# Expert gate and up weights packed into one DRAM array and fetched with one DMA per expert, with the weight-ready semaphore counts to match

A Trainium2 kernel in raw Bass, reviewed for correctness before it was run.

## The reference

~~~python
import math
import jax, jax.numpy as jnp
from jax import lax
import numpy as np
D_MODEL = 1024
BATCH = 1
SEQ = 256
DEPTH = 2
CTX_LEN = 256
GRID_W = 64
Q_BLOCK = 128
ROPE_BASE = 10000.0
NORM_EPS = 1e-6
MLA_HEADS = 8
MLA_NOPE = 64
MLA_ROPE = 32
MLA_V = 64
Q_LORA = 256
KV_LORA = 128
MLA_WIDTH = MLA_HEADS * MLA_V
CONV_CH = 512
CONV_WIDTH = 31
DIFF_HEADS = 4
DIFF_HD = 64
DIFF_WIDTH = DIFF_HEADS * 2 * DIFF_HD
N_BRANCH = 3
IN_SPLITS = (Q_LORA, KV_LORA, MLA_ROPE, 2 * CONV_CH, DIFF_WIDTH, DIFF_WIDTH, DIFF_WIDTH, N_BRANCH * D_MODEL)
IN_COLS = Q_LORA + KV_LORA + MLA_ROPE + 2 * CONV_CH + 3 * DIFF_WIDTH + N_BRANCH * D_MODEL
N_GROUPS = 4
EXPERTS_PER_GROUP = 8
N_EXPERTS = N_GROUPS * EXPERTS_PER_GROUP
TOP_K_IN_GROUP = 2
EXPERT_FF = 256
kernel_name = 'hybrid_mla_conformer_diffattn_hmoe_block'
def rms_norm(x, g):
    xf = x.astype(jnp.float32)
    y = xf * lax.rsqrt(jnp.mean(xf * xf, axis=-1, keepdims=True) + NORM_EPS)
    return (y * g.astype(jnp.float32)).astype(x.dtype)
def layer_norm(x, g, b):
    xf = x.astype(jnp.float32)
    mu = jnp.mean(xf, axis=-1, keepdims=True)
    var = jnp.mean(jnp.square(xf - mu), axis=-1, keepdims=True)
    y = (xf - mu) * lax.rsqrt(var + NORM_EPS) * g.astype(jnp.float32) + b.astype(jnp.float32)
    return y.astype(x.dtype)
def split_cols(p):
    idx = np.cumsum(np.array(IN_SPLITS))[:-1].tolist()
    return jnp.split(p, idx, axis=-1)
def rope_tables(row, col, rot_dim):
    n = rot_dim // 4
    inv = ROPE_BASE ** (-jnp.arange(n, dtype=jnp.float32) / n)
    ang = jnp.concatenate([row[:, None] * inv, col[:, None] * inv], axis=-1)
    return jnp.cos(ang), jnp.sin(ang)
def rope_2d(x, rope):
    cos, sin = rope
    half = x.shape[-1] // 2
    shape = (x.shape[1],) + (1,) * (x.ndim - 3) + (half,)
    cos = cos.reshape(shape)
    sin = sin.reshape(shape)
    x1, x2 = x[..., :half], x[..., half:]
    return jnp.concatenate([x1 * cos - x2 * sin, x1 * sin + x2 * cos], axis=-1).astype(x.dtype)
def attend(q, k, v, scale):
    s = jnp.einsum('bqhd,bkhd->bhqk', q, k).astype(jnp.float32) * scale
    p = jax.nn.softmax(s, axis=-1).astype(v.dtype)
    return jnp.einsum('bhqk,bkhe->bqhe', p, v)
def diff_attend(q, k, v, lam, scale):
    s = jnp.einsum('bqhmd,bkhmd->bhmqk', q, k).astype(jnp.float32) * scale
    p = jax.nn.softmax(s, axis=-1)
    p = p[:, :, 0] - lam * p[:, :, 1]
    return jnp.einsum('bhqk,bkhe->bqhe', p.astype(v.dtype), v)
def sweep_query_blocks(fn, q):
    b, s = q.shape[:2]
    nb = s // Q_BLOCK
    qb = jnp.moveaxis(q.reshape(b, nb, Q_BLOCK, *q.shape[2:]), 1, 0)
    out = jnp.moveaxis(lax.map(fn, qb), 0, 1)
    return out.reshape(b, s, *out.shape[3:])
def mla_qkv(c_q, c_kv, k_r, q_norm_g, w_uq, kv_norm_g, w_ukv, rope):
    b, s = c_q.shape[:2]
    q = (rms_norm(c_q, q_norm_g) @ w_uq).reshape(b, s, MLA_HEADS, MLA_NOPE + MLA_ROPE)
    kv = (rms_norm(c_kv, kv_norm_g) @ w_ukv).reshape(b, s, MLA_HEADS, MLA_NOPE + MLA_V)
    q_nope, q_rope = q[..., :MLA_NOPE], q[..., MLA_NOPE:]
    k_nope, v = kv[..., :MLA_NOPE], kv[..., MLA_NOPE:]
    k_r = k_r[:, :, None, :]
    if rope is not None:
        q_rope = rope_2d(q_rope, rope)
        k_r = rope_2d(k_r, rope)
    q = jnp.concatenate([q_nope, q_rope], axis=-1)
    k = jnp.concatenate([k_nope, jnp.broadcast_to(k_r, (b, s, MLA_HEADS, MLA_ROPE))], axis=-1)
    return q, k, v
def diff_qkv(q, k, v, rope):
    b, s = q.shape[:2]
    q = q.reshape(b, s, DIFF_HEADS, 2, DIFF_HD)
    k = k.reshape(b, s, DIFF_HEADS, 2, DIFF_HD)
    v = v.reshape(b, s, DIFF_HEADS, 2 * DIFF_HD)
    if rope is not None:
        q = rope_2d(q, rope)
        k = rope_2d(k, rope)
    return q, k, v
def project_branches(h, w_in, q_norm_g, w_uq, kv_norm_g, w_ukv, rope_a, rope_d):
    cq, ckv, kr, glu, dq, dk, dv, gates = split_cols(h @ w_in)
    qa, ka, va = mla_qkv(cq, ckv, kr, q_norm_g, w_uq, kv_norm_g, w_ukv, rope_a)
    qd, kd, vd = diff_qkv(dq, dk, dv, rope_d)
    return qa, ka, va, qd, kd, vd, glu, gates
def conformer_conv(glu_in, conv_w, conv_b, ln_g, ln_b):
    a, g = jnp.split(glu_in, 2, axis=-1)
    u = a * jax.nn.sigmoid(g)
    pad = CONV_WIDTH // 2
    u = lax.conv_general_dilated(u, conv_w[:, None, :].astype(u.dtype), (1,), [(pad, pad)],
                                 dimension_numbers=('NWC', 'WIO', 'NWC'),
                                 feature_group_count=CONV_CH) + conv_b
    return jax.nn.silu(layer_norm(u, ln_g, ln_b))
def merge_branches(gates, o_mla, o_conv, o_diff, w_o_mla, w_o_conv, w_o_diff, w_out):
    g = jax.nn.sigmoid(gates).reshape(*gates.shape[:-1], N_BRANCH, D_MODEL)
    y = (g[..., 0, :] * (o_mla @ w_o_mla) + g[..., 1, :] * (o_conv @ w_o_conv)
         + g[..., 2, :] * (o_diff @ w_o_diff))
    return y @ w_out
def hier_moe(h, w_rg, b_rg, w_re, b_re, w_gate, w_up, w_down):
    b, t = h.shape[:2]
    g_logits = (h @ w_rg + b_rg).astype(jnp.float32)
    g_prob = jax.nn.softmax(g_logits, axis=-1)
    g_sel = jnp.argmax(g_logits, axis=-1)
    p_g = jnp.take_along_axis(g_prob, g_sel[..., None], axis=-1)
    e_logits = (h @ w_re + b_re).astype(jnp.float32).reshape(b, t, N_GROUPS, EXPERTS_PER_GROUP)
    e_in = jnp.take_along_axis(e_logits, g_sel[..., None, None], axis=-2)[..., 0, :]
    top_v, top_i = lax.top_k(e_in, TOP_K_IN_GROUP)
    w = jax.nn.softmax(top_v, axis=-1) * p_g
    eid = g_sel[..., None] * EXPERTS_PER_GROUP + top_i
    combine = jnp.einsum('btk,btke->bte', w, jax.nn.one_hot(eid, N_EXPERTS, dtype=jnp.float32))
    combine = combine.astype(h.dtype).reshape(b, t, N_GROUPS, EXPERTS_PER_GROUP)
    y = jnp.zeros(h.shape, h.dtype)
    for g in range(N_GROUPS):
        sl = slice(g * EXPERTS_PER_GROUP, (g + 1) * EXPERTS_PER_GROUP)
        a = jnp.einsum('btd,edf->btef', h, w_gate[sl])
        u = jnp.einsum('btd,edf->btef', h, w_up[sl])
        hid = jax.nn.silu(a) * u * combine[:, :, g, :, None]
        y = y + jnp.einsum('btef,efd->btd', hid, w_down[sl])
    return y
def hybrid_layer(xl, xc, c, c_ctx, layer_idx, update_ctx, rope_a, rope_d,
                 w_ada, b_ada, norm1_g, w_in, q_norm_g, w_uq, kv_norm_g, w_ukv,
                 conv_w, conv_b, conv_ln_g, conv_ln_b, lam_q1, lam_k1, lam_q2, lam_k2, diff_subln_g,
                 w_o_mla, w_o_conv, w_o_diff, w_out, norm2_g, w_rg, b_rg, w_re, b_re,
                 w_gate, w_up, w_down):
    b, s = xl.shape[:2]
    lam_init = 0.8 - 0.6 * math.exp(-0.3 * layer_idx)
    scale_a = 1.0 / math.sqrt(MLA_NOPE + MLA_ROPE)
    scale_d = 1.0 / math.sqrt(DIFF_HD)
    sh1_l, sc1_l, g1_l, sh2_l, sc2_l, g2_l = jnp.split((jax.nn.silu(c) @ w_ada + b_ada)[:, None, :], 6, axis=-1)
    sh1_c, sc1_c, g1_c, sh2_c, sc2_c, g2_c = jnp.split((jax.nn.silu(c_ctx) @ w_ada + b_ada)[None, None, :], 6, axis=-1)
    hl = rms_norm(xl, norm1_g) * (1 + sc1_l) + sh1_l
    hc = rms_norm(xc, norm1_g) * (1 + sc1_c) + sh1_c
    qa_c, ka_c, va_c, qd_c, kd_c, vd_c, glu_c, gates_c = project_branches(
        hc, w_in, q_norm_g, w_uq, kv_norm_g, w_ukv, None, None)
    qa_l, ka_l, va_l, qd_l, kd_l, vd_l, glu_l, gates_l = project_branches(
        hl, w_in, q_norm_g, w_uq, kv_norm_g, w_ukv, rope_a, rope_d)
    lf = lambda p: p.astype(jnp.float32)
    lam = (jnp.exp(jnp.sum(lf(lam_q1) * lf(lam_k1))) - jnp.exp(jnp.sum(lf(lam_q2) * lf(lam_k2)))
           + lam_init)
    def diff_post(o):
        return (rms_norm(o, diff_subln_g) * (1.0 - lam_init)).reshape(*o.shape[:2], DIFF_WIDTH)
    ka_all = jnp.concatenate([ka_c, ka_l], axis=1)
    va_all = jnp.concatenate([va_c, va_l], axis=1)
    kd_all = jnp.concatenate([kd_c, kd_l], axis=1)
    vd_all = jnp.concatenate([vd_c, vd_l], axis=1)
    o_mla_l = sweep_query_blocks(lambda qb: attend(qb, ka_all, va_all, scale_a), qa_l).reshape(b, s, MLA_WIDTH)
    o_diff_l = diff_post(sweep_query_blocks(lambda qb: diff_attend(qb, kd_all, vd_all, lam, scale_d), qd_l))
    o_conv_l = conformer_conv(glu_l, conv_w, conv_b, conv_ln_g, conv_ln_b)
    xl_new = xl + g1_l * merge_branches(gates_l, o_mla_l, o_conv_l, o_diff_l, w_o_mla, w_o_conv, w_o_diff, w_out)
    h2 = rms_norm(xl_new, norm2_g) * (1 + sc2_l) + sh2_l
    xl_new = xl_new + g2_l * hier_moe(h2, w_rg, b_rg, w_re, b_re, w_gate, w_up, w_down)
    if update_ctx:
        o_mla_c = attend(qa_c, ka_c, va_c, scale_a).reshape(b, xc.shape[1], MLA_WIDTH)
        o_diff_c = diff_post(diff_attend(qd_c, kd_c, vd_c, lam, scale_d))
        o_conv_c = conformer_conv(glu_c, conv_w, conv_b, conv_ln_g, conv_ln_b)
        xc = xc + g1_c * merge_branches(gates_c, o_mla_c, o_conv_c, o_diff_c, w_o_mla, w_o_conv, w_o_diff, w_out)
        h2c = rms_norm(xc, norm2_g) * (1 + sc2_c) + sh2_c
        xc = xc + g2_c * hier_moe(h2c, w_rg, b_rg, w_re, b_re, w_gate, w_up, w_down)
    return xl_new, xc
def setup_inputs(seed: int = 0) -> dict:
    key = jax.random.key(seed)
    ks = iter(jax.random.split(key, 48))
    f32 = jnp.float32
    def nrm(shape, scale):
        return jax.random.normal(next(ks), shape, f32) * scale
    L, D = DEPTH, D_MODEL
    return {
        'x': nrm((BATCH, SEQ, D), 1.0),
        'c': nrm((BATCH, D), 1.0),
        'ctx': nrm((BATCH, CTX_LEN, D), 1.0),
        'c_ctx': nrm((D,), 1.0),
        'w_ada': nrm((L, D, 6 * D), 0.5 * D ** -0.5),
        'b_ada': nrm((L, 6 * D), 0.02),
        'norm1_g': 1.0 + nrm((L, D), 0.02),
        'w_in': nrm((L, D, IN_COLS), D ** -0.5),
        'q_norm_g': 1.0 + nrm((L, Q_LORA), 0.02),
        'w_uq': nrm((L, Q_LORA, MLA_HEADS * (MLA_NOPE + MLA_ROPE)), Q_LORA ** -0.5),
        'kv_norm_g': 1.0 + nrm((L, KV_LORA), 0.02),
        'w_ukv': nrm((L, KV_LORA, MLA_HEADS * (MLA_NOPE + MLA_V)), KV_LORA ** -0.5),
        'conv_w': nrm((L, CONV_WIDTH, CONV_CH), CONV_WIDTH ** -0.5),
        'conv_b': nrm((L, CONV_CH), 0.02),
        'conv_ln_g': 1.0 + nrm((L, CONV_CH), 0.02),
        'conv_ln_b': nrm((L, CONV_CH), 0.02),
        'lam_q1': nrm((L, DIFF_HD), 0.1),
        'lam_k1': nrm((L, DIFF_HD), 0.1),
        'lam_q2': nrm((L, DIFF_HD), 0.1),
        'lam_k2': nrm((L, DIFF_HD), 0.1),
        'diff_subln_g': 1.0 + nrm((L, 2 * DIFF_HD), 0.02),
        'w_o_mla': nrm((L, MLA_WIDTH, D), MLA_WIDTH ** -0.5),
        'w_o_conv': nrm((L, CONV_CH, D), CONV_CH ** -0.5),
        'w_o_diff': nrm((L, DIFF_WIDTH, D), DIFF_WIDTH ** -0.5),
        'w_out': nrm((L, D, D), D ** -0.5),
        'norm2_g': 1.0 + nrm((L, D), 0.02),
        'w_rg': nrm((L, D, N_GROUPS), D ** -0.5),
        'b_rg': nrm((L, N_GROUPS), 0.01),
        'w_re': nrm((L, D, N_EXPERTS), D ** -0.5),
        'b_re': nrm((L, N_EXPERTS), 0.01),
        'w_gate': nrm((L, N_EXPERTS, D, EXPERT_FF), D ** -0.5),
        'w_up': nrm((L, N_EXPERTS, D, EXPERT_FF), D ** -0.5),
        'w_down': nrm((L, N_EXPERTS, EXPERT_FF, D), EXPERT_FF ** -0.5),
        'final_g': 1.0 + nrm((D,), 0.02),
    }
def reference(x, c, ctx, c_ctx, w_ada, b_ada, norm1_g, w_in, q_norm_g, w_uq, kv_norm_g, w_ukv,
              conv_w, conv_b, conv_ln_g, conv_ln_b, lam_q1, lam_k1, lam_q2, lam_k2, diff_subln_g,
              w_o_mla, w_o_conv, w_o_diff, w_out, norm2_g, w_rg, b_rg, w_re, b_re,
              w_gate, w_up, w_down, final_g):
    s = x.shape[1]
    rows = s // GRID_W
    row = jnp.repeat(jnp.arange(rows, dtype=jnp.float32), GRID_W)
    col = jnp.tile(jnp.arange(GRID_W, dtype=jnp.float32), rows)
    rope_a = rope_tables(row, col, MLA_ROPE)
    rope_d = rope_tables(row, col, DIFF_HD)
    xl, xc = x, ctx
    for l in range(DEPTH):
        xl, xc = hybrid_layer(
            xl, xc, c, c_ctx, l, l < DEPTH - 1, rope_a, rope_d,
            w_ada[l], b_ada[l], norm1_g[l], w_in[l], q_norm_g[l], w_uq[l], kv_norm_g[l], w_ukv[l],
            conv_w[l], conv_b[l], conv_ln_g[l], conv_ln_b[l], lam_q1[l], lam_k1[l], lam_q2[l], lam_k2[l],
            diff_subln_g[l], w_o_mla[l], w_o_conv[l], w_o_diff[l], w_out[l], norm2_g[l],
            w_rg[l], b_rg[l], w_re[l], b_re[l], w_gate[l], w_up[l], w_down[l])
    return rms_norm(xl, final_g)
_drawn_inputs = setup_inputs
def setup_inputs(seed=0):
    import zlib
    import numpy as np
    out = dict(_drawn_inputs(seed))
    spreads = {}
    factors = {'norm1_g': 8.0,
     'q_norm_g': 8.0,
     'kv_norm_g': 8.0,
     'conv_b': 6.884,
     'conv_ln_g': 8.0,
     'conv_ln_b': 6.509,
     'lam_k1': 3.659,
     'lam_q2': 4.686,
     'lam_k2': 8.0,
     'diff_subln_g': 7.001,
     'norm2_g': 3.168,
     'b_rg': 8.0,
     'b_re': 6.344,
     'final_g': 2.843}
    for name, (base, spread) in spreads.items():
        noise = np.random.default_rng([zlib.crc32(name.encode()), seed]).standard_normal(out[name].shape)
        drawn = base * np.exp(spread * noise) if base else spread * noise
        out[name] = __import__('jax').numpy.asarray(drawn.astype(out[name].dtype))
    for name, factor in factors.items():
        out[name] = (out[name] * factor).astype(out[name].dtype)
    return out
~~~

## The kernel before

This version passed the check below.

Parts that the change does not touch are left out, as marked.

~~~python
import math
from contextlib import ExitStack
import numpy as np
import concourse.bass as bass
from concourse import mybir
D = 1024
KD = D // 128
SEQ, CTX = 256, 256
T = CTX + SEQ
DEPTH = 2
GRID_W = 64
ROPE_BASE = 10000.0
EPS = 1e-6
HA, NOPE, ROPE, VA = 8, 64, 32, 64
QL, KVL = 256, 128
CC, CW = 512, 31
HD, DH = 4, 64
NG, EG, FF = 4, 8, 256
NE = NG * EG
CT = CC // 128
PAD = CW // 2
UP = 256 + 2 * PAD
LW = QL + KVL + ROPE
SLOT = 4096
NRING = 3
NADA = 12
OVER = 15
NBLK = 48
SCALE_A = 1.0 / math.sqrt(NOPE + ROPE)
SCALE_D = 1.0 / math.sqrt(DH)
ROUND = 12582912.0
VEC = {}
# ... lines 33 to 37 left out
NV = _at
CON = {}
# ... lines 40 to 43 left out
NC = _at
RCON = {}
# ... lines 46 to 49 left out
NRC = _at
def build(nc, a):
    f32, i32 = mybir.dt.float32, mybir.dt.int32
    ALU, ACT, AX = mybir.AluOpType, mybir.ActivationFunctionType, mybir.AxisListType
    MUL, ADD, SUB = ALU.mult, ALU.add, ALU.subtract
    ctx = ExitStack()
    def sb(name, shape, dt=f32):
        return ctx.enter_context(nc.sbuf_tensor(name, shape, dt))
    def sem(name):
        return ctx.enter_context(nc.semaphore(name))
    def grid(ap, n):
        return ap.rearrange("p (n m) -> p n m", n=n)
    with ctx:
# ... lines 63 to 79 left out
        P = grid(sb("P", [128, 4 * 512])[:, :], 4)
        PT = grid(sb("PT", [128, 2 * 512])[:, :], 2)
# ... lines 82 to 94 left out
        yg = grid(arena[:, 0:8192], 8)
        gu = [ring[:, 0, 0:4096], ring[:, 1, 0:4096], ring[:, 2, 0:4096], arena[:, 8192:12288]]
        m0 = 12288
        xg = grid(arena[:, m0:m0 + 2048], 2)
# ... lines 99 to 114 left out
        bigs = rtile(8 * 128)
        big = [grid(bigs[:, 128 * n_:128 * n_ + 128], 4) for n_ in range(8)]
        col = [rtile(4) for _ in range(10)]
        c32 = [rtile(32) for _ in range(6)]
# ... lines 119 to 126 left out
        PS = [ctx.enter_context(nc.psum_tensor(f"bank{i}", [128, 512], f32)) for i in range(8)]
        WIDE = {"a": (0, 2, 4, 6), "d": (1, 3, 5, 7)}
        NARROW = {"a": (0,), "d": (1,)}
        bank_of = {}
        CAP = [T // 8, SEQ // 8]
        h2d = [nc.dram_tensor(f"h2_{l}", [8 * CAP[l], D], f32).ap() for l in range(2)]
        yd = [nc.dram_tensor(f"y_{l}", [CAP[l] * NBLK, D], f32).ap() for l in range(2)]
        td = [nc.dram_tensor(f"tok_{l}", [CAP[l] * NBLK, 1], i32).ap() for l in range(2)]
# ... lines 135 to 149 left out
        NAMES = ["scaled", "sq_ready", "stat_ready", "recip_ready", "modded", "shifted",
# ... lines 151 to 156 left out
                 "y_full", "y_act", "y_stored0", "y_stored1", "yg_ready0", "yg_ready1", "weights_ready",
                 "ov_w", "ov_icol", "ov_xg", "ov_pe", "ov_act", "ov_dve", "ov_stored"]
        S = [{n: sem(f"{n}_{l}") for n in NAMES} for l in range(DEPTH)]
        rstd = PT[:, 0, :]
# ... lines 161 to 169 left out
        GATES, ALL = KD * KD, KD * KD + 4 * KD
        MERGE = (1, 0, 2)
# ... lines 172 to 211 left out
        assert not more
        unit_no = {u: i for i, u in enumerate(units)}
        first_of_layer1 = unit_no[("glu", 1, 0)]
        def ada_behind(key):
# ... lines 216 to 228 left out
        def _(pe):
# ... lines 230 to 275 left out
            def used(key, b=None):
                b = b or max("ad", key=lambda n_: made[n_])
                unit_end[key] = (b, len(number[b]))
            def column_tile(b, name, w, q0, cols=128, kk=KD, src=None):
# ... lines 280 to 284 left out
            def row_stats(name, parts):
                ps = begin("a", name)
                for c, (src, t) in enumerate(parts):
                    for j, s_ in enumerate(src):
                        last = mm(ps[:, c:c + 1], s_[:, t * 128:t * 128 + 128], ones[:, 0:1],
                                  j == 0, j == len(src) - 1)
# ... lines 291 to 315 left out
            for l in range(DEPTH):
# ... lines 317 to 332 left out
                w = grid(unit(("lora", l, 0))[:, 0:KD * LW], KD)
                for i, (c0, cols, qq) in enumerate(((0, 128, q0), (128, 128, q0), (256, 128, 0), (384, 32, 0))):
                    column_tile("a", ("lora", l, i), lambda k: w[:, k, c0:c0 + cols], qq, cols, KD, h)
                    if i == 0:
# ... lines 337 to 438 left out
                AU, DU = attn_units(l)
# ... lines 440 to 545 left out
                            ps = begin("a", ("h2", l, t, half))
                            for k in range(4):
                                last = nc.tensor.transpose(ps[:, k * 128:k * 128 + 128],
                                                           h[:, 4 * half + k, t * 128:t * 128 + 128], ident)
                            end("a", last)
                h2_turn(range(qt0, qt0 + 2))
                TT = 4 - qt0
                pe.wait_ge(s["mask_ready"], 1)
                ps = begin("d", ("rank", l))
                for j in range(TT):
                    for t in range(j, TT + 1):
                        last = mm(ps[:, t * 32:t * 32 + 32], ones[:, :] if j < t else rcon_at("tri"), big[4][:, j, :],
                                  j == t == 0, (j, t) == (TT - 1, TT))
                end("d", last)
                h2_turn(range(qt0 + 2, 4))
                C = (T - q0) // 8
                all_empty()
                def gather_turn(par, full_sem):
                    for k in range(KD):
                        last = nc.tensor.transpose(PS[2 + par][:, k * C:k * C + C], xg[0:C, par, k * 128:k * 128 + 128],
                                                   ident[0:C, 0:C])
                    last.then_inc(full_sem, 1)
                def up_products(par, slot, full_sem):
                    w = slot.rearrange("p (g k m) -> p g k m", g=2, k=KD)
                    for k in range(KD):
                        for g in range(2):
                            last = mm(PS[4 + par][64 * g:64 * g + C, 0:FF], xgt[:, par, k * C:k * C + C], w[:, g, k, :],
                                      k == 0, k == KD - 1)
                    last.then_inc(full_sem, 1)
                def hidden_turn(par, full_sem):
                    for k in range(2):
                        last = nc.tensor.transpose(PS[0][:, k * C:k * C + C], hid[0:C, par, k * 128:k * 128 + 128],
                                                   ident[0:C, 0:C])
                    last.then_inc(full_sem, 1)
                def down_products(par, slot, full_sem):
                    w = grid(slot, 2)
                    for k in range(2):
                        for n in range(2):
                            last = mm(PS[6 + par][64 * n:64 * n + C, :], hidt[:, par, k * C:k * C + C],
                                      w[:, k, n * 512:n * 512 + 512], k == 0, k == 1)
                    last.then_inc(full_sem, 1)
                def do_turn(j, i):
                    wait_apart(pe, s[f"xg_ready{j % 2}"], i * 32 + 16 * (j // 2 + 1))
                    if not (isinstance(i, int) and 4 * i + j < 2):
                        wait_apart(pe, s["xgt_ready"], i * 4 + j - 1)
                    gather_turn(j % 2, s["xgt_full"])
                def do_up(j, i):
                    pe.wait_ge(s[f"gu_ready{j}"], i * 32 + 32)
                    pe.wait_ge(s["xgt_ready"], i * 4 + j + 1)
                    if not (isinstance(i, int) and 4 * i + j < 2):
                        pe.wait_ge(s["hid_ready"], i * 4 + j - 1)
                    up_products(j % 2, gu[j], s["gu_full"])
                def do_hidden(j, i):
                    wait_apart(pe, s["hid_ready"], i * 4 + j + 1)
                    if not (isinstance(i, int) and 4 * i + j < 1):
                        wait_apart(pe, s["hidt_ready"], i * 4 + j)
                    hidden_turn(j % 2, s["ht_full"])
                def do_down(j, i):
                    pe.wait_ge(s[f"wd_ready{j}"], i * 16 + 16)
                    pe.wait_ge(s["hidt_ready"], i * 4 + j + 1)
                    if not (isinstance(i, int) and 4 * i + j < 2):
                        pe.wait_ge(s["y_act"], i * 4 + j - 1)
                    down_products(j % 2, wd[:, j, :], s["y_full"])
                def group(i, first, last):
                    for j in range(4):
                        do_up(j, i)
                        if not (last and j == 3):
                            jn, inn = (j + 1, i) if j < 3 else (0, i + 1)
                            do_turn(jn, inn)
                        if not (first and j == 0):
                            jp, ip = (j - 1, i) if j > 0 else (3, i - 1)
                            do_down(jp, ip)
                        do_hidden(j, i)
                do_turn(0, 0)
                group(0, True, False)
                with pe.Fori(1, NE // 4 - 1) as i:
                    group(i, False, False)
                group(NE // 4 - 1, False, True)
                do_down(3, NE // 4 - 1)
                nx = pe.value_load(meta[l][0:1, 15:16], min_val=0, max_val=OVER)
                with pe.If(nx > 0):
                    pe.wait_ge(s["y_act"], NE)
                    def extra(j):
                        wait_apart(pe, s["ov_xg"], 16 * j + 16)
                        gather_turn(0, s["ov_pe"])
                        pe.wait_ge(s["ov_w"], 48 * j + 48)
                        pe.wait_ge(s["ov_act"], 3 * j + 1)
                        up_products(0, gu[0], s["ov_pe"])
                        wait_apart(pe, s["ov_dve"], 3 * j + 2)
                        hidden_turn(0, s["ov_pe"])
                        pe.wait_ge(s["ov_dve"], 3 * j + 3)
                        down_products(0, wd[:, 0, :], s["ov_pe"])
                    extra(0)
                    with pe.If(nx > 1):
                        with pe.Fori(1, OVER) as j:
                            with pe.If(nx > j):
                                extra(j)
                pe.wait_ge(s["weights_ready"], 1)
                pe.wait_ge(s["y_act"], NE)
                for t in range(qt0, 4):
                    pe.wait_ge(s[f"yg_ready{(t - qt0) // (TT // 2)}"], 16 * TT)
                    for half in range(2):
                        ps = begin("d", ("mix", l, t, half))
                        for k in range(4):
                            for m in range(2):
                                n = 2 * (t - qt0) + m
                                c = (4 * half + k) * 128
                                last = mm(ps[:, k * 128:k * 128 + 128], yg[:, n, c:c + 128],
                                          bigs[:, 128 * n:128 * n + 128], m == 0, m == 1)
                        end("d", last)
            s = S[1]
            norm_sums(1, "nf", 2, 2, False)
        @block.scalar
        def _(act):
            A, Dn = number["a"], number["d"]
            own = [0]
            def f(out, in_, fn, **kw):
                return nc.scalar.activation(out, in_, fn, **kw)
            eps = small[:, 0:1]
            def take(key):
                act.wait_ge(full["a"], A[key])
                return bank_of[key]
            def ada_raw(key):
                for n in ada_behind(key):
                    ps = take(units[n])
                    give(f(ada_tmp(n), ps[:, :], ACT.Copy))
            def give(ins):
                ins.then_inc(empty["a"], 1)
            def square(s, k, t0, seen):
                if k >= 4:
                    act.wait_ge(s["ssq"], seen + k - 3)
                f(sqt(k)[:, t0 * 128:T], x[:, k, t0 * 128:T], ACT.Square).then_inc(s["sq_ready"], 1)
            def root(key, c0, n, scale, psc=0, done=True):
# ... lines 679 to 690 left out
            BOTH = [(1, 0, CTX), (0, CTX, T)]
# ... lines 692 to 697 left out
            for l in range(DEPTH):
# ... lines 699 to 702 left out
                SEGS = BOTH if l == 0 else BOTH[1:]
# ... lines 704 to 782 left out
                AU, DU = attn_units(l)
# ... lines 784 to 882 left out
                C = NQ // 8
# ... lines 884 to 889 left out
                def gate_tanh(j, i):
                    act.wait_ge(s["gu_full"], i * 4 + j + 1)
                    if not (isinstance(i, int) and 4 * i + j < 2):
                        act.wait_ge(s["hid_ready"], i * 4 + j - 1)
                    f(gt[0:C, j % 2, :], PS[4 + j % 2][0:C, 0:FF], ACT.Tanh, scale=0.5).then_inc(s["gtanh"], 1)
                def y_out(j, i):
                    p = j % 2
# ... lines 897 to 901 left out
                    for n in range(2):
                        act.dma_start(yrow[0:C, bass.ds(i * 4 + j, 1), n * 512:n * 512 + 512],
                                      yy[64 * n:64 * n + C, p:p + 1, 0:512]).then_inc(s[f"y_stored{p}"], 16)
                def group(i, first, last):
# ... lines 906 to 918 left out
                with act.If(nx > 0):
                    act.wait_ge(s["y_stored0"], 32 * NE // 2)
                    def extra(j):
                        act.wait_ge(s["ov_pe"], 4 * j + 1)
                        f(xgt[:, 0, 0:KD * C], PS[2][:, 0:KD * C], ACT.Copy).then_inc(s["ov_act"], 1)
                        act.wait_ge(s["ov_pe"], 4 * j + 2)
                        f(gt[0:C, 0, :], PS[4][0:C, 0:FF], ACT.Tanh, scale=0.5).then_inc(s["ov_act"], 1)
                        act.wait_ge(s["ov_pe"], 4 * j + 4)
                        f(yy[0:64 + C, 0, 0:512], PS[6][0:64 + C, :], ACT.Copy).then_inc(s["ov_act"], 1)
                        act.wait_ge(s["ov_act"], 3 * j + 3)
                        for n in range(2):
                            act.dma_start(yrow[0:C, bass.ds(NE + j, 1), n * 512:n * 512 + 512],
                                          yy[64 * n:64 * n + C, 0:1, 0:512]).then_inc(s["ov_stored"], 16)
                        wait_apart(act, s["ov_stored"], 32 * j + 32)
# ... lines 933 to 942 left out
        def _(dve):
            A, Dn = number["a"], number["d"]
            own = [0]
            V = nc.vector
# ... lines 947 to 960 left out
            def ada_evac(key):
                _, la, u = key
                ps = take(("adaT", la, u))
                give(V.tensor_tensor(ada[la][:, 4 * u:4 * u + 4, :], grid(ps[:, 0:8], 4),
                                     vec_at(la, "b_ada")[:, 4 * u:4 * u + 4].unsqueeze(2).to_broadcast([128, 4, 2]), op=ADD))
            def scales(l, which):
                dve.wait_ge(empty["d"], max(Dn[("adaT", l, u)] for u in {0: (0, 1, 2, 3), 1: (8, 9), 2: (4, 5)}[which]))
# ... lines 968 to 971 left out
                c0 = (KD, 4 * KD)[which]
                g = vec_at(l, ("norm1_g", "norm2_g")[which]).unsqueeze(2).to_broadcast([128, KD, 2])
                ins = stt(mod[l][:, which * KD:which * KD + KD, :], ada[l][:, c0:c0 + KD, :], 1.0, g, ADD, MUL)
                if which == 0:
# ... lines 976 to 989 left out
            BOTH = [(1, 0, CTX), (0, CTX, T)]
# ... lines 991 to 1020 left out
            for l in range(DEPTH):
# ... lines 1022 to 1025 left out
                SEGS = BOTH if l == 0 else BOTH[1:]
# ... lines 1027 to 1034 left out
                CONV = [(tap, c) for c2 in (0, 2) for tap in range(CW) for c in (c2, c2 + 1)]
# ... lines 1036 to 1086 left out
                def swapped_sin(dst, src, nth, wait):
                    dve.wait_ge(s["rope_pool"], wait) if wait else dve.wait_ge(full["a"], A[("loraS", l)])
                    for o_, i_ in ((0, 1), (1, 0), (2, 3), (3, 2)):
                        ins = V.tensor_tensor(dst[32 * o_:32 * o_ + 32], src[32 * i_:32 * i_ + 32, :, CTX:T],
                                              con_at("sin_d")[32 * i_:32 * i_ + 32, :].unsqueeze(1).to_broadcast([32, HD, SEQ]),
                                              op=MUL)
                    ins.then_inc(s["rope_part"], 1)
# ... lines 1094 to 1132 left out
                AU, DU = attn_units(l)
                nA = len(AU)
                nlam = small[:, 9 + l:10 + l]
                def peak(g, banks, nk, scale, tiles):
                    c = 8 * (g % 8)
                    for m, b in enumerate(banks):
                        dve.wait_ge(s["scores"], tiles + m + 1)
                        ins = V.reduce_max(am[:, c + m:c + m + 1], PS[b][:, 0:nk], AX.X)
# ... lines 1141 to 1228 left out
                give(V.tensor_tensor(lg[:, 0:nt, :], grid(ps[:, 0:36 * nt], nt),
                                     vec_at(l, "b_r").unsqueeze(1).to_broadcast([128, nt, NG + NE]), op=ADD))
                dve.wait_ge(empty["d"], Dn[("router", l)])
                def over(c, n):
                    return c[:, 0:nt].unsqueeze(2).to_broadcast([128, nt, n])
                def row(r, n):
                    return r.unsqueeze(1).to_broadcast([128, nt, n])
                def first_max(values, n, desc, top, tmp, hot, best):
                    step(V.reduce_max(best[:, 0:nt], values, AX.X))
# ... lines 1238 to 1241 left out
                B = [b_[:, 0:nt, :] for b_ in big]
# ... lines 1243 to 1247 left out
                for t in range(nt):
                    ins = V.tensor_tensor(B[0][:, t, :].rearrange("p (g e) -> p g e", g=NG),
                                          lg[:, t, NG:].rearrange("p (g e) -> p g e", g=NG),
                                          g4[2][:, t, :].unsqueeze(2).to_broadcast([128, NG, EG]), op=ADD)
                step(ins)
                first_max(B[0], NE, rcon_at("desc32"), col[1], B[1], B[2], col[2])
# ... lines 1254 to 1263 left out
                C = NQ // 8
# ... lines 1265 to 1288 left out
                for m in range(2):
                    step(V.tensor_tensor(B[7], B[1], B[2 + m], op=MUL))
                    step(V.reduce_sum(col[0][:, 0:nt], B[7], AX.X))
                    step(V.tensor_copy(sl[:, m, 0:nt], col[0][:, 0:nt]))
                step(V.tensor_tensor(cmp15, cum.unsqueeze(1).to_broadcast([128, OVER, NE]),
                                     rcon_at("nth").unsqueeze(2).to_broadcast([128, OVER, NE]), op=ALU.is_le))
                step(V.reduce_sum(ov15[:, 0:OVER], cmp15, AX.X))
                step(V.tensor_copy(ov15[:, OVER:OVER + 1], cum[:, NE - 1:NE]))
# ... lines 1297 to 1300 left out
                def hidden(j, i):
                    p = j % 2
                    dve.wait_ge(s["gtanh"], i * 4 + j + 1)
                    if not (isinstance(i, int) and 4 * i + j < 2):
                        dve.wait_ge(s["ht_full"], i * 4 + j - 1)
                    stt(hid[0:C, p, :], gt[0:C, p, :], 1.0, PS[4 + p][0:C, 0:FF], ADD, MUL).then_inc(hid_half, 1)
                    dve.wait_ge(hid_half, 32 * l + i * 4 + j + 1)
                    V.tensor_tensor(hid[0:C, p, :], hid[0:C, p, :], PS[4 + p][64:64 + C, 0:FF], op=MUL) \
                        .then_inc(s["hid_ready"], 1)
                def hidden_copy(j, i):
# ... lines 1311 to 1323 left out
                with dve.If(nx > 0):
                    def extra(j):
                        dve.wait_ge(s["ov_act"], 3 * j + 2)
                        stt(hid[0:C, 0, :], gt[0:C, 0, :], 1.0, PS[4][0:C, 0:FF], ADD, MUL).then_inc(s["ov_dve"], 1)
                        dve.wait_ge(s["ov_dve"], 3 * j + 1)
                        V.tensor_tensor(hid[0:C, 0, :], hid[0:C, 0, :], PS[4][64:64 + C, 0:FF], op=MUL) \
                            .then_inc(s["ov_dve"], 1)
                        dve.wait_ge(s["ov_pe"], 4 * j + 3)
# ... lines 1332 to 1352 left out
        def _(pool):
            A, Dn = number["a"], number["d"]
            own = [0]
            G = nc.gpsimd
# ... lines 1357 to 1372 left out
            for l in range(DEPTH):
# ... lines 1374 to 1382 left out
                if l == 0:
# ... lines 1384 to 1387 left out
                    for ll in range(DEPTH):
                        pool.dma_start(yd[ll].rearrange("(r b) d -> r b d", b=NBLK)[:, NE:, :],
                                       arena[0:CAP[ll], 0:D].unsqueeze(1).to_broadcast([CAP[ll], NBLK - NE, D])) \
                            .then_inc(y_zeroed, 16)
                pool.wait_ge(s["kr_ready"], 1)
# ... lines 1393 to 1396 left out
                def rotate(part, rows, q, t, cos, sin, heads):
                    pool.wait_ge(s["rope_part"], part)
                    r = slice(*rows)
                    if sin is not None:
                        step(G.tensor_tensor(t, t, con_at(sin)[r, :].unsqueeze(1).to_broadcast([rows[1] - rows[0], heads, SEQ]), op=MUL))
                    step(G.tensor_tensor(q[r, :, CTX:T], q[r, :, CTX:T],
                                         con_at(cos)[r, :].unsqueeze(1).to_broadcast([rows[1] - rows[0], heads, SEQ]), op=MUL))
                    pool.wait_ge(pool_step, own[0])
                    G.tensor_tensor(q[r, :, CTX:T], q[r, :, CTX:T], t, op=ADD).then_inc(s["rope_pool"], 1)
# ... lines 1406 to 1423 left out
                C = NQ // 8
                pool.wait_ge(zeroed, 16 * DEPTH)
                pool.wait_ge(s["slots_ready"], 1)
                for t in range(nt):
                    for m in range(2):
                        pool.indirect_dma_start(out=td[l][:, :], out_offset=bass.IndirectOffsetOnAxis(ap=sl[:, m, t:t + 1], axis=0),
                                                in_=tok[:, t:t + 1], in_offset=None).then_inc(s["tokens_moved"], 16)
                pool.wait_ge(s["tokens_moved"], 16 * 2 * nt)
# ... lines 1432 to 1434 left out
                def gather(j, i):
                    p = j % 2
                    if not (isinstance(i, int) and 4 * i + j < 2):
                        pool.wait_ge(s["xgt_full"], i * 4 + j - 1)
                    G.tensor_copy(icol[0:C, p:p + 1], idx[0:C, bass.ds(i * 4 + j, 1)]).then_inc(s["icol_ready"], 1)
                    wait_apart(pool, s["icol_ready"], i * 4 + j + 1)
                    pool.indirect_dma_start(out=xg[0:C, p, :], out_offset=None, in_=h2d[l][:, :],
                                            in_offset=bass.IndirectOffsetOnAxis(ap=icol[0:C, p:p + 1], axis=0)) \
                        .then_inc(s[f"xg_ready{p}"], 16)
                for j in range(4):
                    gather(j, 0)
                with pool.Fori(1, NE // 4) as i:
                    for j in range(4):
                        gather(j, i)
                nx = pool.value_load(meta[l][0:1, 15:16], min_val=0, max_val=OVER)
                with pool.If(nx > 0):
                    pool.wait_ge(s["xgt_full"], NE - 1)
                    def extra(j):
                        G.tensor_copy(icol[0:C, 0:1], idx[0:C, bass.ds(NE + j, 1)]).then_inc(s["ov_icol"], 1)
                        wait_apart(pool, s["ov_icol"], j + 1)
                        pool.indirect_dma_start(out=xg[0:C, 0, :], out_offset=None, in_=h2d[l][:, :],
                                                in_offset=bass.IndirectOffsetOnAxis(ap=icol[0:C, 0:1], axis=0)) \
                            .then_inc(s["ov_xg"], 16)
                        wait_apart(pool, s["ov_stored"], 32 * j + 32)
                    extra(0)
                    with pool.If(nx > 1):
                        with pool.Fori(1, OVER) as j:
                            with pool.If(nx > j):
                                extra(j)
                for p in range(2):
                    pool.wait_ge(s[f"y_stored{p}"], 32 * NE // 2)
                for t in range(nt):
                    p = t // (nt // 2)
                    for m in range(2):
                        pool.indirect_dma_start(out=yg[:, 2 * t + m, :], out_offset=None, in_=yd[l][:, :],
                                                in_offset=bass.IndirectOffsetOnAxis(ap=sl[:, m, t:t + 1], axis=0)) \
                            .then_inc(s[f"yg_ready{p}"], 16)
            add_squares(S[1], range(KD), 2, 2)
        @block.sync
        def _(sp):
            Dn = number["d"]
            sp.dma_start(silc[:, 16:32], a["cvec"]).then_inc(loaded, 16)
            sp.dma_start(vec, a["vecs"]).then_inc(loaded, 16)
            sp.dma_start(con[:, :], a["con"]).then_inc(loaded, 16)
            sp.dma_start(fing[:, :], a["final_g"]).then_inc(loaded, 16)
            sp.dma_start(rcon, a["rcon"]).then_inc(loaded, 16)
            def load(n):
                kind, l, i = units[n]
                slot, src = ring[:, n % NRING, :], a["out_w" if kind == "out" else kind[:2] if kind[:2] in ("mg", "mo") else kind]\
                    [l, int(kind[2]) if kind[:2] in ("mg", "mo") else i]
                if n >= NRING:
                    b, e = unit_end[units[n - NRING]]
                    sp.wait_ge(full[b], e)
                sp.dma_start(slot[:, 0:src.shape[1]], src).then_inc(ring_ready[n % NRING], 16)
            def expert(l, j, i, e):
                s = S[l]
                if not (isinstance(i, int) and i == 0):
                    sp.wait_ge(s["gu_full"], i * 4 + j - 3)
                for m, n_ in enumerate(("w_gate", "w_up")):
                    sp.dma_start(gu[j][:, 2048 * m:2048 * m + 2048].unsqueeze(1),
                                 a[n_][l][bass.ds(e, 1)].rearrange("e p n -> p e n")).then_inc(s[f"gu_ready{j}"], 16)
                if not (isinstance(i, int) and i == 0):
                    sp.wait_ge(s["y_full"], i * 4 + j - 3)
                sp.dma_start(wd[:, j:j + 1, :], a["w_down"][l][bass.ds(e, 1)].rearrange("e p n -> p e n")) \
                    .then_inc(s[f"wd_ready{j}"], 16)
            sp.dma_start(x, a["x"]).then_inc(x_loaded, 16)
            n = 0
            for l in range(DEPTH):
                s = S[l]
                while n < len(units) and (l == 1 or n < first_of_layer1):
                    load(n)
                    n += 1
                    if n == NRING and l == 0:
                        sp.dma_start(wr, a["router"][0]).then_inc(router_loaded, 16)
                b, e = unit_end[("out", l, 1)]
                sp.wait_ge(full[b], e)
                last = {m % NRING: unit_end[units[m]] for m in range(n - NRING, n)}
                for j in range(4):
                    if j in last:
                        sp.wait_ge(full[last[j][0]], last[j][1])
                    expert(l, j, 0, j)
                if l == 0:
                    sp.wait_ge(full["d"], Dn[("router", 0)])
                    sp.dma_start(wr, a["router"][1]).then_inc(router_loaded, 16)
                with sp.Fori(1, NE // 4) as i:
                    for j in range(4):
                        expert(l, j, i, i * 4 + j)
                sp.wait_ge(s["slots_ready"], 1)
                nx = sp.value_load(meta[l][0:1, 15:16], min_val=0, max_val=OVER)
                with sp.If(nx > 0):
                    sp.wait_ge(s["gu_full"], NE - 3)
                    sp.wait_ge(s["y_full"], NE - 3)
                    def extra(j):
                        e = sp.value_load(meta[l][0:1, bass.ds(j, 1)], min_val=0, max_val=NE - 1)
                        for m, n_ in enumerate(("w_gate", "w_up")):
                            sp.dma_start(gu[0][:, 2048 * m:2048 * m + 2048].unsqueeze(1),
                                         a[n_][l][bass.ds(e, 1)].rearrange("e p n -> p e n")).then_inc(s["ov_w"], 16)
                        sp.dma_start(wd[:, 0:1, :], a["w_down"][l][bass.ds(e, 1)].rearrange("e p n -> p e n")) \
                            .then_inc(s["ov_w"], 16)
                        wait_apart(sp, s["ov_stored"], 32 * j + 32)
                    extra(0)
                    with sp.If(nx > 1):
                        with sp.Fori(1, OVER) as j:
                            with sp.If(nx > j):
                                extra(j)
                sp.wait_ge(s["gu_full"], NE)
                for p in range(2):
                    sp.wait_ge(s[f"yg_ready{p}"], 32 * (2 if l == 0 else 1))
            sp.wait_ge(out_ready, 1)
            sp.dma_start(a["out"].rearrange("(k p) t -> p k t", p=128), h[:, :, CTX:T]).then_inc(out_stored, 16)
            sp.wait_ge(out_stored, 16)
def tables():
    con = np.zeros((128, NC), np.float32)
    con[:, 0:128] = np.eye(128)
    con[:, 128:130] = np.arange(128)[:, None] % 32 == np.arange(2)
    tok = np.arange(SEQ)
    row, colm = (tok // GRID_W).astype(np.float32), (tok % GRID_W).astype(np.float32)
    for dim, c, s_, rows in ((2 * DH // 2, "cos_d", "sin_d", None), (ROPE, "cos_a", "sin_a", 64)):
        n = dim // 4
        inv = (np.float32(ROPE_BASE) ** (-np.arange(n, dtype=np.float32) / np.float32(n))).astype(np.float32)
        ang = np.concatenate([row[:, None] * inv, colm[:, None] * inv], -1).astype(np.float32)
        cos, sin = np.cos(ang).T, np.sin(ang).T
        if rows is None:
            con[:, CON[c][0]:CON[c][1]] = np.concatenate([cos] * 4)
            con[:, CON[s_][0]:CON[s_][1]] = np.concatenate([sin, -sin] * 2)
        else:
            con[rows:rows + 32, CON[c][0]:CON[c][1]] = np.concatenate([cos] * 2)
            con[rows:rows + 32, CON[s_][0]:CON[s_][1]] = np.concatenate([-sin, sin])
    r = np.zeros((128, NRC), np.float32)
    r[:, 0:128] = np.triu(np.ones((128, 128)), 1)
    for n_, v in (("desc4", np.arange(NG, 0, -1)), ("desc32", np.arange(NE, 0, -1)), ("expert", np.arange(NE)),
                  ("nth", np.arange(OVER))):
        r[:, RCON[n_][0]:RCON[n_][1]] = v
    r[:, RCON["token"][0]:RCON["token"][1]] = np.arange(128)[:, None] + 128 * np.arange(4)
    return con, r
def kernel(x, c, ctx, c_ctx, w_ada, b_ada, norm1_g, w_in, q_norm_g, w_uq, kv_norm_g, w_ukv, conv_w, conv_b,
           conv_ln_g, conv_ln_b, lam_q1, lam_k1, lam_q2, lam_k2, diff_subln_g, w_o_mla, w_o_conv, w_o_diff, w_out,
           norm2_g, w_rg, b_rg, w_re, b_re, w_gate, w_up, w_down, final_g):
    import concourse.bacc as bacc
    from concourse.bass_utils import run_bass_kernel_spmd as run
    L = DEPTH
    A = np.asarray
    def rows(w, k):
        w = A(w)
        return w.reshape(L, k, 128, w.shape[-1]).transpose(0, 2, 1, 3)
    def flat(w, lead):
        w = np.ascontiguousarray(w)
        return w.reshape(w.shape[:lead] + (-1,))
    def part(v):
        v = A(v)
        return v.reshape(L, -1, 128).transpose(0, 2, 1)
    def alike(v):
        v = A(v)
        return np.broadcast_to(v[:, None, :], (L, 128, v.shape[-1]))
    win = rows(w_in, KD)
    o_glu, o_q = LW, LW + 2 * CC
    o_k, o_v, o_g = o_q + HD * 2 * DH, o_q + 2 * HD * 2 * DH, o_q + 3 * HD * 2 * DH
    glu = win[..., o_glu:o_q].reshape(L, 128, KD, 2, 2, 2, 128)
    gates = win[..., o_g:].reshape(L, 128, KD, 3, KD, 128)
    wo = np.concatenate([rows(w, 4) for w in (w_o_mla, w_o_conv, w_o_diff)], 2).reshape(L, 128, 12, KD, 128)
    con, rcon = tables()
    vecs = np.concatenate([part(norm1_g), part(norm2_g), part(b_ada), part(q_norm_g), part(kv_norm_g),
                           A(conv_w).reshape(L, CW, CT, 128).transpose(0, 3, 2, 1).reshape(L, 128, CT * CW),
                           part(conv_b), part(conv_ln_g), part(conv_ln_b), part(diff_subln_g),
                           alike(lam_q1), alike(lam_k1), alike(lam_q2), alike(lam_k2), alike(b_rg), alike(b_re)], 2)
    arrays = {
        "cvec": np.stack([A(c)[0], A(c_ctx)], 1).reshape(KD, 128, 2).transpose(1, 0, 2).reshape(128, 2 * KD),
        "vecs": vecs.transpose(1, 0, 2),
        "con": con, "rcon": rcon,
        "final_g": A(final_g).reshape(KD, 128).T,
        "x": np.concatenate([A(ctx)[0], A(x)[0]], 0).T.reshape(KD, 128, T).transpose(1, 0, 2),
        "router": np.concatenate([rows(w_rg, KD), rows(w_re, KD)], 3),
        "ada": flat(rows(w_ada, KD).reshape(L, 128, KD, NADA, 512).transpose(0, 3, 1, 2, 4), 3),
        "lora": flat(win[:, None, :, :, 0:LW], 3),
        "glu": flat(glu.transpose(0, 4, 1, 2, 5, 3, 6), 3),
        "dq": flat(win[:, None, :, :, o_q:o_k], 3),
        "dk": flat(win[:, None, :, :, o_k:o_v], 3),
        "dv": flat(win[:, None, :, :, o_v:o_g], 3),
        "ukv": np.concatenate([flat(rows(w_uq, 2), 2), A(w_ukv)], 2)[:, None],
        "mg": flat(gates.transpose(0, 3, 4, 1, 2, 5)[:, [1, 0, 2]].reshape(L, 6, 4, 128, KD, 128)
                   .transpose(0, 1, 3, 2, 4, 5), 3),
        "mo": flat(wo.reshape(L, 128, 3, 4, KD, 128).transpose(0, 2, 1, 4, 3, 5)[:, [1, 0, 2]], 3),
        "out_w": flat(rows(w_out, KD).reshape(L, 128, KD, 2, 512).transpose(0, 3, 1, 2, 4), 3),
        "w_gate": A(w_gate).reshape(L, NE, KD, 128, FF).transpose(0, 1, 3, 2, 4).reshape(L, NE, 128, KD * FF),
        "w_up": A(w_up).reshape(L, NE, KD, 128, FF).transpose(0, 1, 3, 2, 4).reshape(L, NE, 128, KD * FF),
        "w_down": A(w_down).reshape(L, NE, 2, 128, D).transpose(0, 1, 3, 2, 4).reshape(L, NE, 128, 2 * D),
    }
    nc = bacc.Bacc("TRN2", target_bir_lowering=False, num_devices=1)
    aps, given = {}, {}
    for name, v in arrays.items():
        v = np.ascontiguousarray(v)
        given[f"{name}_in"] = v
        aps[name] = nc.dram_tensor(f"{name}_in", v.shape, mybir.dt.float32, kind="ExternalInput").ap()
    out = nc.dram_tensor("result", (D, SEQ), mybir.dt.float32, kind="ExternalOutput").ap()
    build(nc, dict(aps, out=out))
    r = run(nc, [given], core_ids=[0])
    return np.ascontiguousarray(r.results[0]["result"].T).reshape(1, SEQ, D)
~~~

## The change

Each expert's gate and up matrices went into the two halves of one 4096-column slot through two 1 MiB DMAs. The host now concatenates them into `w_gu`, so one 2 MiB DMA fills the slot. This halves the number of gate/up transfers on the sync queue and makes each one larger. The thresholds on `gu_ready{j}` and `ov_w` are rescaled to one DMA per gate/up pair.

~~~diff
--- before.py
+++ after.py
@@ -589,9 +589,9 @@
                     if not (isinstance(i, int) and 4 * i + j < 2):
                         wait_apart(pe, s["xgt_ready"], i * 4 + j - 1)
                     gather_turn(j % 2, s["xgt_full"])
                 def do_up(j, i):
-                    pe.wait_ge(s[f"gu_ready{j}"], i * 32 + 32)
+                    pe.wait_ge(s[f"gu_ready{j}"], i * 16 + 16)
                     pe.wait_ge(s["xgt_ready"], i * 4 + j + 1)
                     if not (isinstance(i, int) and 4 * i + j < 2):
                         pe.wait_ge(s["hid_ready"], i * 4 + j - 1)
                     up_products(j % 2, gu[j], s["gu_full"])
@@ -627,9 +627,9 @@
                     pe.wait_ge(s["y_act"], NE)
                     def extra(j):
                         wait_apart(pe, s["ov_xg"], 16 * j + 16)
                         gather_turn(0, s["ov_pe"])
-                        pe.wait_ge(s["ov_w"], 48 * j + 48)
+                        pe.wait_ge(s["ov_w"], 32 * j + 32)
                         pe.wait_ge(s["ov_act"], 3 * j + 1)
                         up_products(0, gu[0], s["ov_pe"])
                         wait_apart(pe, s["ov_dve"], 3 * j + 2)
                         hidden_turn(0, s["ov_pe"])
@@ -1489,11 +1489,10 @@
             def expert(l, j, i, e):
                 s = S[l]
                 if not (isinstance(i, int) and i == 0):
                     sp.wait_ge(s["gu_full"], i * 4 + j - 3)
-                for m, n_ in enumerate(("w_gate", "w_up")):
-                    sp.dma_start(gu[j][:, 2048 * m:2048 * m + 2048].unsqueeze(1),
-                                 a[n_][l][bass.ds(e, 1)].rearrange("e p n -> p e n")).then_inc(s[f"gu_ready{j}"], 16)
+                sp.dma_start(gu[j].unsqueeze(1), a["w_gu"][l][bass.ds(e, 1)].rearrange("e p n -> p e n")) \
+                    .then_inc(s[f"gu_ready{j}"], 16)
                 if not (isinstance(i, int) and i == 0):
                     sp.wait_ge(s["y_full"], i * 4 + j - 3)
                 sp.dma_start(wd[:, j:j + 1, :], a["w_down"][l][bass.ds(e, 1)].rearrange("e p n -> p e n")) \
                     .then_inc(s[f"wd_ready{j}"], 16)
@@ -1525,11 +1524,10 @@
                     sp.wait_ge(s["gu_full"], NE - 3)
                     sp.wait_ge(s["y_full"], NE - 3)
                     def extra(j):
                         e = sp.value_load(meta[l][0:1, bass.ds(j, 1)], min_val=0, max_val=NE - 1)
-                        for m, n_ in enumerate(("w_gate", "w_up")):
-                            sp.dma_start(gu[0][:, 2048 * m:2048 * m + 2048].unsqueeze(1),
-                                         a[n_][l][bass.ds(e, 1)].rearrange("e p n -> p e n")).then_inc(s["ov_w"], 16)
+                        sp.dma_start(gu[0].unsqueeze(1), a["w_gu"][l][bass.ds(e, 1)].rearrange("e p n -> p e n")) \
+                            .then_inc(s["ov_w"], 16)
                         sp.dma_start(wd[:, 0:1, :], a["w_down"][l][bass.ds(e, 1)].rearrange("e p n -> p e n")) \
                             .then_inc(s["ov_w"], 16)
                         wait_apart(sp, s["ov_stored"], 32 * j + 32)
                     extra(0)
@@ -1614,10 +1612,10 @@
         "mg": flat(gates.transpose(0, 3, 4, 1, 2, 5)[:, [1, 0, 2]].reshape(L, 6, 4, 128, KD, 128)
                    .transpose(0, 1, 3, 2, 4, 5), 3),
         "mo": flat(wo.reshape(L, 128, 3, 4, KD, 128).transpose(0, 2, 1, 4, 3, 5)[:, [1, 0, 2]], 3),
         "out_w": flat(rows(w_out, KD).reshape(L, 128, KD, 2, 512).transpose(0, 3, 1, 2, 4), 3),
-        "w_gate": A(w_gate).reshape(L, NE, KD, 128, FF).transpose(0, 1, 3, 2, 4).reshape(L, NE, 128, KD * FF),
-        "w_up": A(w_up).reshape(L, NE, KD, 128, FF).transpose(0, 1, 3, 2, 4).reshape(L, NE, 128, KD * FF),
+        "w_gu": np.concatenate([A(w).reshape(L, NE, KD, 128, FF).transpose(0, 1, 3, 2, 4).reshape(L, NE, 128, KD * FF)
+                                for w in (w_gate, w_up)], 3),
         "w_down": A(w_down).reshape(L, NE, 2, 128, D).transpose(0, 1, 3, 2, 4).reshape(L, NE, 128, 2 * D),
     }
     nc = bacc.Bacc("TRN2", target_bir_lowering=False, num_devices=1)
     aps, given = {}, {}
~~~

## The check

The check is the build for the chip, then a run in the instruction-level simulator with its race detector on. The run must end, and the outputs must be finite and agree with the reference within bounds. The ways it can end:

A. it passes
B. a data race: two accesses to the same memory (SBUF, PSUM or DRAM) that nothing orders, a PSUM bank conflict among them
C. a semaphore race: a wait that different increments can meet, or an increment or clear that is not ordered with a wait and can change what the wait sees
D. deadlock or hang: instructions wait on each other for ever, whether the build finds the cycle, the simulator stops, or the run times out
E. NaN or inf turns up in an output or on the way
F. wrong values: finite, but they differ from the reference by more than the check allows
G. a read of memory that was never written or still holds another tile's data, or an access out of bounds
H. the build refuses the kernel: no space, an operand or instruction that the hardware rules do not allow, or a check of the builder such as low-precision accumulation
I. the chip stops the program with an error

## The review, before the run

**Semaphore counts, main loop.** This is the riskiest part, because every threshold had to move with the number of DMAs.
- `expert` now raises `gu_ready{j}` by 16 per call. It runs once with `i = 0` and then under `sp.Fori(1, NE // 4)`, so 8 calls per slot and a final value of 128.
- The tensor engine waits for `i * 16 + 16`: 16 in `group(0, ...)`, 32 to 112 in its loop over 1..6, and 128 in `group(7, ...)`. Each wait needs exactly that trip's whole DMA.
- A leftover 32 would have hung, and too small a value would have let a read run early. Neither is present.
- The semaphores are per layer (`S[l]`), so layer 1 starts from zero.

**Can a later DMA meet an earlier wait?** The DMA for trip `i` waits for `gu_full >= i * 4 + j - 3`. That is the completion of up product `4(i-1)+j`, which itself follows the tensor engine's `gu_ready` wait for trip `i-1`. One gate/up DMA per slot is therefore in flight at a time. The Trainium skill, "DMA: Bandwidth & Descriptors", says only the full 16 means that all data landed, and 16 per trip is what is waited for.

**Overflow path.** `extra` on the sync queue now issues two DMAs on `ov_w`, one for `w_gu` and one for `w_down`: 32 per trip. The wait is `32 * j + 32`, so both must be complete. The next trip's loads follow `wait_apart(sp, s["ov_stored"], 32 * j + 32)`, so they cannot fill this trip's count. The other `ov_*` counts do not depend on the number of weight DMAs.

**Similar-looking counts left alone.** `i * 32 + 16 * (j // 2 + 1)` on `xg_ready` counts two gathers per parity per group and is still right. `wd_ready{j}` was already 16 per trip. The `32 * NE // 2` on `y_stored` counts output stores.

**Slot reuse.** The new DMA writes the union of the two former destinations, after the same waits.
- On the first trip, slots 0 to 2 wait through `last[j]`.
- Slot 3 is `arena[:, 8192:12288]`. It stands behind the `("out", l, 1)` wait as before and ends exactly at `m0 = 12288`, where `xg` starts.
- Layer 1's ring loads still follow `sp.wait_ge(s["gu_full"], NE)`.

**Shapes.** `gu[j].unsqueeze(1)` is [128, 1, 4096]. `a["w_gu"][l][bass.ds(e, 1)]` is [1, 128, 4096] and becomes [128, 1, 4096]. `gu[j]` is already an access pattern, since `up_products` calls `slot.rearrange` on it.

**Layout.** Each part is `(L, NE, 128, KD * FF)`, that is (2, 32, 128, 2048). Concatenation on axis 3 in the order `(w_gate, w_up)` puts gate in columns 0..2047 and up in 2048..4095. `"p (g k m) -> p g k m", g=2, k=KD` reads g=0 as gate and g=1 as up, k-major with 256 columns. The tanh reads partitions `0:C` (gate) and the multiply reads `64:64 + C` (up), unchanged. Every byte the DMA held before is the same.

**DMA legality.** 128 rows of 16 KiB are far below the descriptor limit. The glu units already load 4096 columns per partition into the same ring. The runtime expert index was already used in this form. The largest expert offset is 31 × 2 MiB, and the whole tensor is 128 MiB, well inside 32-bit addressing.

**Names.** The sync block is shown whole and holds the visible users of `w_gate` and `w_up`. Both are converted, and `aps` is built from `arrays`, so `w_gu` exists. The arguments `w_gate` and `w_up` remain for the host.

**Numerics.** No arithmetic or its order changes.

**Least trusted place.** It is the pair of thresholds on `gu_ready{j}` and `ov_w`, together with the chance that an omitted line also uses either semaphore or an old array name. The only consumer of the gate/up weights is the tensor engine's `up_products`, and both of its call sites are shown and updated.

Chances: A 95%, B 1%, C 0.5%, D 1%, E 0.3%, F 0.7%, G 0.3%, H 1%, I 0.2%.

Forecast: A.

## The result

The version passed the check. It also gave the right result on a Trainium2 chip.

## Which parts matter

Each of these was run through the same check:

- the change without its part at lines 593 to 593 (from `pe.wait_ge(s[f"gu_ready{j}"], i * 32 + 32)`) of the kernel before: deadlocked ("DeadlockException: Deadlock detected! / simulate(): machine quiescent with 15 timeline(s) still parked — deadlock: /   core 0 I-1863: parked on SemWait { wait: SyncWait { sync_type: semaphore, id: 162, ant_name: Some("gu_ready0_0"), wait_mode: sem_ge_imm, wait_value: Some(32), wait_reg: None }, receive_overhead_ns: 12 }")

## Why

The change joins two arrays into one and turns two DMAs into one. It holds because the count on every affected semaphore moved with the number of DMAs, and because the joined array puts the same bytes in the same places.

**Main weight wait.** `expert` raises `gu_ready{j}` by 16 once per trip. The tensor engine waits with `pe.wait_ge(s[f"gu_ready{j}"], i * 16 + 16)`. Slot `j` is filled 8 times per layer, so the count ends at 128. The last wait, at i = 7, is for 128.

**The slip that was run.** With this wait left at `i * 32 + 32`, the run deadlocked. The tool shows a wait on `gu_ready0_0` with `wait_value: Some(32)`. That name is slot 0 of layer 0, and 32 is the old threshold at i = 0, so the waiter is the tensor engine's first `do_up`, for j = 0.

- In the sync queue's code, `expert(l, 0, 0, 0)` comes first and raises the count to 16. The next increment of this semaphore is in the `sp.Fori` loop that follows, at i = 1, j = 0.
- That increment stands behind `sp.wait_ge(s["gu_full"], i * 4 + j - 3)`, which there is a wait for 1.
- In the tensor engine's code, the first increment of `gu_full` comes from `up_products`, which stands after the parked wait in the same `do_up`.

So the tensor engine waits for the sync queue's second fill of slot 0, and that fill waits for the tensor engine's first up product. The message prints only this one of the 15 parked timelines. The other half of the cycle is read from the code.

**The opposite slip (not run).** A threshold below the full count could let `up_products` read the slot before all its data had landed. The new one requires all 16 of the current trip. The trip's own increments cannot be filled in by a later DMA, because that DMA needs `gu_full` at 4i + j − 3 for its own i. That is exactly the count reached by the slot's previous up product.

**Overflow weights.** `ov_w` receives 16 from the gate/up DMA and 16 from the down DMA, and the wait became `32 * j + 32`. The next trip's loads stand behind `wait_apart(sp, s["ov_stored"], 32 * j + 32)`, so two trips' increments do not mix. Had 48 stayed, the first extra trip would have offered only 32, and the sync queue would have waited for a store that depends on the parked products (not run). First use of slot 0 here waits for `gu_full` and `y_full` at `NE - 3` = 29, the counts after expert 28, the slot's last main-loop reader.

**Layout.** Joining `(w_gate, w_up)` on axis 3 gives gate in columns 0 to 2047 and up in 2048 to 4095. `"p (g k m) -> p g k m", g=2, k=KD` reads them in that order. Reversed, tanh would have been applied to the up product, and the values would have been wrong with no error (not run).

**Not settled.** Nothing shown says whether `nx` exceeded 0 in the checked run, so the pass does not prove that the `ov_w` count was exercised. That count rests on the code. No timing is shown either, so the benefit of the larger DMA is not established.

## On a chip

The version also gave the right result on a Trainium2 chip, so for these inputs the chip run agrees with the simulator's pass. On other inputs, the Trainium skill's page "DMA: Bandwidth & Descriptors" is why the thresholds matter on silicon: only the full 16 shows that all of a DMA's data has landed, and the new waits ask for it. Whether the chip run entered the overflow branch, and whether it ran faster, rests on nothing shown.

## The review in hindsight

The forecast was right. The deciding step was counting increments against waits over all trips: "16 in `group(0, ...)`, 32 to 112 in its loop over 1..6, and 128 in `group(7, ...)`", set beside eight fills of 16 per slot. The remark "A leftover 32 would have hung" was borne out by the run with that line left out, on the first wait of slot 0.

There are two small gaps. The hang was asserted without drawing its cycle, although the review's next paragraph gives both links for another purpose: the wait `sp.wait_ge(s["gu_full"], i * 4 + j - 3)` on the refill, and the up product that follows the `gu_ready` wait. The overflow count was checked correctly, but the review did not say that it runs only when `nx > 0`, so a pass might not test it.

## What to carry to other kernels

When several DMAs on one semaphore are merged into one that still adds 16, rescale every wait that counts them, and check it at the first, middle and last trip against the increments actually issued. A threshold left too high can close a cycle through the slot's own refill, as the run with the old wait did. Only the full 16 of a DMA means that its data has landed, so the new threshold must not fall below 16 for each DMA issued on that semaphore up to and including the one waited for. Count the waits inside runtime conditions in the same way, because a passing run may not have entered them.
